# A change to a kernel

A Trainium2 kernel in Tile. Each change is traced through the code before it is run; then its result is given, and at the end why.

## The inputs

From the reference program:

~~~python
D_MODEL = 1024
BATCH = 1
SEQ = 256
DEPTH = 1
CHUNK = 64
N_ATTN_HEADS = 8
HEAD_DIM = 64
D_ATTN = N_ATTN_HEADS * HEAD_DIM
D_LRU = D_MODEL - D_ATTN
N_LRU_BLOCKS = 8
LRU_BLOCK = D_LRU // N_LRU_BLOCKS
CONV_WIDTH = 4
LRU_C = 8.0
N_IDX_HEADS = 8
IDX_DIM = 64
TOPK_MAX = 256
Q_BLOCK = 128
NUM_BUCKETS = 32
MAX_DISTANCE = 128
D_FF = 2816
N_MOD = 9
EPS = 1e-6
SPLIT_SIZES = (D_ATTN, D_ATTN, D_ATTN, N_IDX_HEADS * IDX_DIM, IDX_DIM, N_IDX_HEADS, D_LRU, D_LRU)
D_IN = sum(SPLIT_SIZES)
DEPTH_2 = 2
HGRN_WIDTH = D_MODEL // 4
HGRN_HEADS = HGRN_WIDTH // HEAD_DIM
HGRN_KEY_DIM = HEAD_DIM
HGRN_VAL_DIM = HEAD_DIM
HGRN_KEY_WIDTH = HGRN_HEADS * HGRN_KEY_DIM
HGRN_CHUNK = 64
ATTN_WIDTH = 3 * D_MODEL // 8
ATTN_HEADS = ATTN_WIDTH // HEAD_DIM
DILATED_PAIRS = ((128, 1), (512, 4), (2048, 16))
ATTN_BLOCK = 128
MAX_DISTANCE_2 = 2048
SSM_WIDTH = D_MODEL - HGRN_WIDTH - ATTN_WIDTH
SSM_HEADS = SSM_WIDTH // HEAD_DIM
SSM_GROUPS = 2
SSM_STATE = 128
SSM_CONV = 4
def setup_inputs(seed=0):
    out = dict(first_inputs(seed))
    for name, value in second_inputs(seed + 1).items():
        if name != "x":
            out[name + "_2"] = value
    return out
def setup_inputs(seed=0):
    import zlib
    import numpy as np
    out = dict(_drawn_inputs(seed))
    spreads = {}
    factors = {'lru_conv_b': 3.131,
     'lru_b_a': 8.0,
     'lru_b_i': 8.0,
     'hgrn_norm_w_2': 8.0,
     'q_norm_w_2': 8.0,
     'k_norm_w_2': 8.0,
     'rel_bias_2': 5.023,
     'ssm_conv_b_2': 3.081,
     'ssm_d_2': 8.0,
     'ssm_norm_w_2': 3.837,
     'ffn_norm_w_2': 8.0,
     'peer_w_query_2': 3.271,
     'peer_sub_keys_2': 3.271,
     'peer_down_2': 3.576,
     'peer_up_2': 3.219}
    for name, (base, spread) in spreads.items():
        noise = np.random.default_rng([zlib.crc32(name.encode()), seed]).standard_normal(out[name].shape)
        drawn = base * np.exp(spread * noise) if base else spread * noise
        out[name] = jnp.asarray(drawn.astype(out[name].dtype))
    for name, factor in factors.items():
        out[name] = (out[name] * factor).astype(out[name].dtype)
    return out
~~~

## The kernel

This version passes the check below. Parts that the changes do not touch are left out, as marked.

~~~python
import math
import numpy as np
import concourse.bass as bass
import concourse.tile as tile
from concourse import mybir
F32 = mybir.dt.float32
F32R = mybir.dt.float32r
F16 = mybir.dt.float16
I32 = mybir.dt.int32
U32 = mybir.dt.uint32
AF = mybir.ActivationFunctionType
ALU = mybir.AluOpType
# ... lines 13 to 44 left out
def constants():
# ... lines 46 to 48 left out
    after = (i[:, None] > i[None, :]).astype(np.float32)
# ... lines 50 to 68 left out
    for a, half in enumerate((64, 32, 16, 8, 4, 2, 1)):
# ... lines 70 to 82 left out
def layout(inp):
# ... lines 84 to 88 left out
    parts, at = [], 0
    def col(name, a):
# ... lines 91 to 93 left out
        parts.append(a)
        at += a.shape[1]
    col("bada", f["b_ada"][0])
    for n in ("ffn1_pre_g", "ffn1_post_g", "mix_pre_g", "mix_post_g", "ffn2_pre_g", "ffn2_post_g"):
# ... lines 98 to 130 left out
    for a, n in enumerate(("lru_w_a", "lru_w_i")):
# ... lines 132 to 135 left out
    for l in range(2):
# ... lines 137 to 152 left out
        row = np.concatenate([f["ssm_dt_bias_2"][l], f["ssm_a_log_2"][l], np.repeat(f["ssm_d_2"][l], 64),
                              f["ssm_norm_w_2"][l], np.tile(f["hgrn_norm_w_2"][l], 4)])
        o[f"rows{l}"] = row.reshape(1, -1)
    return {k: np.ascontiguousarray(v) for k, v in o.items()}
ROW = {"dtb": (0, 6), "alog": (6, 12), "d": (12, 396), "snorm": (396, 780), "hnorm": (780, 1036)}
def program(tc, I, out, dbg=None, stop=None):
    nc = tc.nc
    V, S, T, G = nc.vector, nc.scalar, nc.tensor, nc.gpsimd
# ... lines 161 to 163 left out
    cst = es.enter_context(tc.tile_pool(name="cst", bufs=1))
    ring = es.enter_context(tc.tile_pool(name="ring", bufs=4))
    tiny = es.enter_context(tc.tile_pool(name="tiny", bufs=4))
    mm = es.enter_context(tc.tile_pool(name="mm", bufs=4, space=PSUM))
    acc = es.enter_context(tc.tile_pool(name="acc", bufs=2, space=PSUM))
    dram = es.enter_context(tc.tile_pool(name="dram", bufs=1, space=bass.MemoryType.DRAM))
    def bank(name="b"):
        return mm.tile([128, 512], F32, name="mm", tag="mm")
    x = cst.tile([128, 2, 1024], F32, name="x")
    for tb in range(2):
# ... lines 174 to 179 left out
    ident, upto, after = (cpk[:, 128 * i:128 * i + 128] for i in range(3))
# ... lines 181 to 192 left out
        raw = ring.tile([128, 1024], F32, name="raw", tag="raw")
        nc.sync.dma_start(raw[:, :n], ap)
        return raw
    def split(raw, n=1024, at=None):
        if at is None:
            hi = ring.tile([128, 1024], F32R, name="whi", tag="whi", bufs=RING)
# ... lines 199 to 201 left out
        S.copy(hi[:, :n], raw[:, :n])
# ... lines 203 to 207 left out
        e.tensor_tensor(lo[:, :n], raw[:, :n], hi[:, :n].bitcast(F32), ALU.subtract)
# ... lines 209 to 211 left out
    def split_act(pool, src, n, name, bufs=1):
        hi = pool.tile([128, n], F32R, name=name + "h", bufs=bufs)
        lo = pool.tile([128, n], F32R, name=name + "l", bufs=bufs)
        S.copy(hi, src)
        V.tensor_tensor(lo, src, hi.bitcast(F32), ALU.subtract)
# ... lines 217 to 225 left out
        S.activation(scr, src, AF.Square, accum_out=ss)
        return ss
    hh = [cst.tile([128, 4, 256], F32R, name=f"hh{i}") for i in range(2)]
    hl = [cst.tile([128, 4, 256], F32R, name=f"hl{i}") for i in range(2)]
    def scoped(name):
        return tc.tile_pool(name=name, bufs=1, reuse_waits="tile")
    def put_parts(ps, tb, g, scale, shift, pool):
        c = slice(tb * 128, tb * 128 + 128)
        hi, lo = hh[g][:, :, c], hl[g][:, :, c]
        if scale is not None:
            h32 = pool.tile([128, 4, 128], F32, name="h32", bufs=3)
            if shift is None:
                V.tensor_tensor(h32, ps, scale[:, 4 * g:4 * g + 4, None].to_broadcast([128, 4, 128]), ALU.mult)
            else:
                for k in range(4):
                    q = 4 * g + k
                    if k < 2:
                        V.tensor_scalar(h32[:, k], ps[:, k], scale[:, q:q + 1], shift[:, q:q + 1], op0=ALU.mult, op1=ALU.add)
                    else:
                        S.activation(h32[:, k], ps[:, k], AF.Identity, bias=shift[:, q:q + 1], scale=scale[:, q:q + 1])
            ps = h32
        S.copy(hi, ps)
        V.tensor_tensor(lo, ps, hi.bitcast(F32), ALU.subtract)
    def norm_tb(tb, scale, shift, pool):
# ... lines 250 to 252 left out
        V.tensor_scalar(dg, ident, r, None, op0=ALU.mult)
        for g in range(2):
            ps = bank().rearrange("p (k n) -> p k n", k=4)
            for k in range(4):
                T.matmul(ps[:, k], x[:, tb, (4 * g + k) * 128:(4 * g + k + 1) * 128], dg, start=True, stop=True)
            put_parts(ps, tb, g, scale, shift, pool)
    def begin(update, scale, shift, values=None, spare=None):
        ws, pss = [], [None, None]
        if values is not None:
            aps, per, n = values
            at = [spare.tile([128, 1024], F32R, name=f"spare{p}") for p in "hl"]
            ws = [weights(ap, per * n) for ap in aps[:3]] + [weights(aps[3], per * n, at)]
        with scoped("norm") as pool:
            for tb in range(2):
                update(tb)
                norm_tb(tb, scale, shift, pool)
                if values is not None:
                    pss[tb] = bank()[:, :n]
                    proj_t1(pss[tb], ws, per, n, tb)
        return pss
    def hT(part, k, lo=0, n=256):
        return (hh if part == 0 else hl)[k // 4][:, k % 4, lo:lo + n]
# ... lines 275 to 280 left out
    def proj_t1(ps, ws, per, n, tb, c0=0):
        for c, w in enumerate(ws):
# ... lines 283 to 288 left out
    def rows_of(ys, parts, tb, held, first, last):
        c = slice(tb * 128, tb * 128 + 128)
        for k, (hi, lo) in held:
            ph, pl = parts(k)
            for p_, w_ in ((ph, hi), (ph, lo), (pl, hi)):
                for h in range(2):
                    w = slice(h * 512, h * 512 + 512)
                    T.matmul(ys[tb][:, h], p_[:, c], w_[:, w], start=k == first and p_ is ph and w_ is hi,
                             stop=k == last and p_ is pl)
    def bank2():
        return acc.tile([128, 2, 512], F32, name="b2", tag="y")
    def acc_pair():
        return [acc.tile([128, 2, 512], F32, name=f"y{tb}", tag="y") for tb in range(2)]
    class Weave:
        def __init__(self):
            self.live = []
        def add(self, *gens):
            self.live += gens
        def step(self, n=1):
            for _ in range(n):
                if self.live:
                    g = self.live.pop(0)
                    if next(g, 1) is None:
                        self.live.append(g)
        def drain(self):
            while self.live:
                self.step()
# ... lines 316 to 325 left out
        raw = load(I["wada"][j, k])
        V.scalar_tensor_tensor(mscr, raw, 1.0, sc, op0=ALU.mult, op1=ALU.mult, accum_out=modp[:, q:q + 1])
# ... lines 328 to 335 left out
    def pace(gen, rate):
        owed = 0.0
        while True:
            owed += rate
            while owed >= 1.0:
                owed -= 1.0
                next(gen, None)
            yield
# ... lines 344 to 347 left out
    def post_row(i, j, g, by, pool):
        V.scalar_tensor_tensor(pst[:, i], mod[:, j * 8:j * 8 + 8], by, colv(g), op0=ALU.mult, op1=ALU.mult)
        row = pool.tile([128, 1024], F32, name="mrow")
        for h in range(2):
            ps = bank()
            dg = pool.tile([128, 512], F32, name="mdiag", bufs=1)
            for k in range(4):
                V.tensor_scalar(dg[:, k * 128:(k + 1) * 128], ident, pst[:, i, 4 * h + k:4 * h + k + 1], None, op0=ALU.mult)
            T.matmul(ps, ones, dg, start=True, stop=True)
            S.copy(row[:, h * 512:(h + 1) * 512], ps)
        return row
    def residual(ys, row, pool):
        def update(tb):
# ... lines 361 to 363 left out
            V.scalar_tensor_tensor(scr, y, r, row, op0=ALU.mult, op1=ALU.mult)
# ... lines 365 to 370 left out
    def ffn(name, pool, scope, extra, row_of, first):
# ... lines 372 to 374 left out
        for f in range(NFF):
            if f < len(first):
                ps = first[f]
            else:
                ps = bank().rearrange("p (a n) -> p a n", a=2)
# ... lines 380 to 386 left out
            S.copy(hdh[:, f], hd)
            V.tensor_tensor(hdl[:, f], hd, hdh[:, f].bitcast(F32), ALU.subtract)
            if f >= len(first):
                next(extra)
                next(extra)
            if f == NFF - 3:
                row = row_of()
# ... lines 394 to 397 left out
        held = []
        for k in range(NFF):
            at = None
            if k >= NFF - TAIL:
                at = [tail.tile([128, 1024], F32R, name=f"tail{k}{p}") for p in "hl"]
            held.append((k, weights(dn[k], at=at)))
            next(extra)
            if at is None:
# ... lines 406 to 408 left out
        for tb in range(2):
            rows_of(ys, parts, tb, held, 0, NFF - 1)
        return ys, row, tail
# ... lines 412 to 415 left out
        V.tensor_scalar(t[1], t[0], 2.0, None, op0=ALU.add)
# ... lines 417 to 419 left out
        V.tensor_scalar(t[2], t[1], 1.0 / 19, None, op0=ALU.mult)
        for k in range(8, 0, -1):
            V.scalar_tensor_tensor(t[2], t[2], 1.0 / (2 * k + 1), t[1], op0=ALU.add, op1=ALU.mult)
        V.scalar_tensor_tensor(t[2], t[2], 1.0, t[0], op0=ALU.add, op1=ALU.mult)
        V.tensor_scalar(t[3], z, 0.0, None, op0=ALU.max)
        V.scalar_tensor_tensor(t[4], t[2], 2.0, t[3], op0=ALU.mult, op1=ALU.add)
        return t[4]
    def bias_rows(name, rel, oh, rows, heads, pool):
        w = pool.tile([rows, heads], F32, name="brel" + name)
        if rows > 32:
            V.memset(w, 1.0)
        nc.scalar.dma_start(w[:32], I[rel])
        o = pool.tile([rows, 512], F32, name="boh" + name)
        nc.scalar.dma_start(o, I[oh])
        ps = bank()
        T.matmul(ps[:heads], w, o, start=True, stop=True)
        r = pool.tile([heads, 384], F32, name="brow" + name)
        S.copy(r, ps[:heads, :384])
        d = dram.tile([heads, 128, 384], F32, name="bd" + name)
        nc.scalar.dma_start(d, r[:, None, :].to_broadcast([heads, 128, 384]))
        return d
    def bias_load(d, heads, pool):
        t = pool.tile([128, heads, 256], F32, name="bias")
        a = d[:]
        G.dma_start(t, bass.AP(tensor=a.tensor, offset=a.offset + 127, ap=[[383, 128], [128 * 384, heads], [1, 256]]))
        return t
    def attend(pool, tb, heads, qT, kT, bias, extra, PTs, rcs):
        nk = (tb + 1) * 128
        off = 256 - nk
        sm = pool.tile([128, heads], F32, name=f"sm{tb}")
# ... lines 450 to 464 stand in the diff
            V.tensor_scalar(nm[:, :, :n], nm[:, :, :n], -1.0, None, op0=ALU.mult)
            for a in range(2):
                for i in range(n):
                    h = 2 * (h0 + i) + a
                    S.activation(L[:, a, i, :nk], L[:, a, i, :nk], AF.Exp, bias=nm[:, a, i:i + 1], accum_out=sm[:, h:h + 1])
            yield
            for a in range(2):
                pt = bank().rearrange("p (i n) -> p i n", i=2)
                for i in range(n):
                    for sb in range(tb + 1):
                        c = slice(sb * 128, sb * 128 + 128)
                        T.transpose(pt[:, i, c], L[:, a, i, c], ident)
                S.copy(PT[:, 2 * h0 + a:2 * h0 + a + 2 * n - 1:2], pt[:, :n, :nk])
            yield
        rc = pool.tile([128, heads], F32, name=f"rc{tb}")
        V.reciprocal(rc, sm)
        PTs[tb], rcs[tb] = PT, rc
    def attend_v(tb, heads, PT, rc, v, o_sb):
        po = bank()
        for h in range(heads):
            for sb in range(tb + 1):
                T.matmul(po[:, h * 64:h * 64 + 64], PT[:, h, sb * 128:sb * 128 + 128], v[:, sb, h * 64:h * 64 + 64],
                         start=sb == 0, stop=sb == tb)
        V.tensor_tensor(o_sb.rearrange("p (h d) -> p h d", h=heads), po[:, :heads * 64].rearrange("p (h d) -> p h d", h=heads),
                        rc[:, :, None].to_broadcast([128, heads, 64]), ALU.mult)
    def rsqrt(pool, a, rows, w, name):
        y = pool.tile([rows, w], F32, name=name + "y")
        u = pool.tile([rows, w], F32, name=name + "u")
        yi, ui = y.bitcast(I32), u.bitcast(I32)
        V.tensor_scalar(ui, a.bitcast(I32), 1, None, op0=ALU.arith_shift_right)
        V.tensor_scalar(yi, ui, -1.0, float(0x5f3759df), op0=ALU.mult, op1=ALU.add)
        for _ in range(3):
# ... lines 497 to 500 left out
    def first_tiles(pool):
        with scoped("first") as p2:
            xT = p2.tile([128, 8, 256], F32, name="xT")
            for tb in range(2):
# ... lines 505 to 508 left out
                for g in range(2):
                    ps = bank().rearrange("p (k n) -> p k n", k=4)
                    for k in range(4):
                        T.matmul(ps[:, k], x[:, tb, (4 * g + k) * 128:(4 * g + k + 1) * 128], dg, start=True, stop=True)
                    S.copy(xT[:, 4 * g:4 * g + 4, tb * 128:tb * 128 + 128], ps)
            banks = [bank().rearrange("p (a n) -> p a n", a=2) for _ in range(4)]
            for _ in range(2):
                b2 = bank2()
                banks += [b2[:, u].rearrange("p (a n) -> p a n", a=2) for u in range(2)]
            for k in range(8):
                mod_col(1, k)
                mod_col(0, k)
                c = slice(k, k + 1)
                V.tensor_tensor(mod[:, 8 + k:9 + k], modp[:, 8 + k:9 + k], colv("bada")[:, 8 + k:9 + k], ALU.add)
                V.scalar_tensor_tensor(scl[:, 0, c], mod[:, 8 + k:9 + k], 1.0, colv("ffn1_pre_g")[:, c], op0=ALU.add, op1=ALU.mult)
                V.tensor_tensor(mod[:, c], modp[:, c], colv("bada")[:, c], ALU.add)
                h32 = p2.tile([128, 256], F32, name="h32", bufs=2)
                V.tensor_scalar(h32, xT[:, k], scl[:, 0, c], mod[:, c], op0=ALU.mult, op1=ALU.add)
                S.copy(hT(0, k), h32)
                V.tensor_tensor(hT(1, k), h32, hT(0, k).bitcast(F32), ALU.subtract)
                for u in range(2):
                    hi, lo = (v.rearrange("p (f a m) -> p f a m", a=2, m=128) for v in weights(I["ffn1_k"][k, u]))
                    for f in range(NEARLY // 2):
                        for a in range(2):
                            ps = banks[u * (NEARLY // 2) + f][:, a]
                            T.matmul(ps, hi[:, f, a], hT(0, k), start=k == 0 and a == 0, stop=False)
                            T.matmul(ps, hi[:, f, a], hT(1, k), start=False, stop=False)
                            T.matmul(ps, lo[:, f, a], hT(0, k), start=False, stop=k == 7 and a == 1)
            return banks
    def run_ffn(name, i, j0, js, post_g, nxt):
        with tc.tile_pool(name=name, bufs=1, reuse_waits="tile") as pool:
            first = first_tiles(pool) if name == "ffn1" else []
            more = mods_of(js)
            scope = ExitStack()
            ys, row, tail = ffn(name, pool, scope, pace(more, max(len(js) * 8.0 / 46, 0.25)), lambda: post_row(i, j0 + 2, post_g, 0.5, pool), first)
            for _ in more:
                pass
# ... lines 546 to 557 stand in the diff
            w.step(step)
    def begin_mix1(update, pool):
        pre_scale(1, 4, "mix_pre_g")
        return begin(update, scl[:, 1], mod[:, 24:32], ([I["win_v"][c] for c in range(4)], 2, 512), pool)
    def begin_ffn2(update, pool):
        pre_scale(2, 7, "ffn2_pre_g")
        begin(update, scl[:, 2], mod[:, 48:56])
    share[0] = SHARE_FFN1
    pv = run_ffn("ffn1", 0, 0, [2, 3, 4, 5], "ffn1_post_g", begin_mix1)
    say("x1", x)
    if stop == "x1":
        es0.close()
        es.close()
        return
    with tc.tile_pool(name="pre", bufs=1) as pre:
        bt1 = bias_rows("a", "rel1", "oh1", 32, 8, pre)
        bt2 = bias_rows("b", "rel2", "oh2", 33, 6, pre)
    def mixer1(pool, pv, nxt):
        v = pool.tile([128, 2, 512], F32, name="v")
        for tb in range(2):
            S.copy(v[:, tb], pv[tb])
# ... lines 579 to 585 stand in the diff
        xp = pool.tile([128, 4, 259], F32, name="xp")
        gl = pool.tile([128, 4, 256], F32, name="gl")
        G.memset(xp[:, :, 0:3], 0.0)
# ... lines 589 to 604 stand in the diff
            sp = softplus(pool, nlam, 4, "spl")
            sp8 = pool.tile([128, 2, 4], F32, name="sp8")
            V.tensor_scalar(sp8[:, 0], sp, -8.0, None, op0=ALU.mult)
            V.tensor_scalar(sp8[:, 1], sp, 4.0, None, op0=ALU.mult)
            yield
            for t in range(4):
                S.activation(xc[:, t], xp[:, t, 0:256], AF.Identity, bias=colv("lru_conv_b")[:, t:t + 1], scale=colv("lconv0")[:, t:t + 1])
                for j in range(1, 4):
                    V.scalar_tensor_tensor(xc[:, t], xp[:, t, j:j + 256], colv(f"lconv{j}")[:, t:t + 1], xc[:, t],
                                           op0=ALU.mult, op1=ALU.add)
                yield
            for t in range(4):
                ps = bank().rearrange("p (a n) -> p a n", a=2)
                for a in range(2):
                    T.matmul(ps[:, a], bd[:, a, t], xc[:, t], start=True, stop=True)
                S.activation(gr[:, t], ps[:, 0], AF.Sigmoid, bias=colv("lru_b_a")[:, t:t + 1])
                S.activation(gi[:, t], ps[:, 1], AF.Sigmoid, bias=colv("lru_b_i")[:, t:t + 1])
                V.tensor_tensor(gi[:, t], gi[:, t], xc[:, t], ALU.mult)
                if t % 2:
                    yield
            th = pool.tile([128, 4, 256], F32, name="th", tag="qi")
            for t in range(4):
                S.activation(th[:, t], gr[:, t], AF.Tanh, scale=sp8[:, 1, t:t + 1])
            for t in range(4):
                S.activation(gr[:, t], gr[:, t], AF.Exp, scale=sp8[:, 0, t:t + 1])
            S.activation(th, th, AF.Sqrt)
            yield
            for t in range(4):
                V.scalar_tensor_tensor(th[:, t], gr[:, t], 1.0, th[:, t], op0=ALU.add, op1=ALU.mult)
# ... lines 634 to 640 stand in the diff
            yield
            ps = bank()
            for t in range(4):
                T.matmul(ps[:, :256], ones, xc[:, t], start=t == 0, stop=t == 3)
            lr = pool.tile([128, 256], F32, name="lr")
            V.tensor_scalar(lr, ps[:, :256], 1.0 / 512, EPS, op0=ALU.mult, op1=ALU.add)
# ... lines 647 to 655 stand in the diff
                nk = (tb + 1) * 128
                for h0 in (0, 2):
                    pss = bank2().rearrange("p a (i n) -> p a i n", i=2)
                    for i in range(2):
                        for e in range(2):
                            r = slice(e * 64, e * 64 + 64)
                            T.matmul(pss[:, e, i, :nk], qi[r, h0 + i, tb * 128:tb * 128 + 128], ki[r, :nk], start=True, stop=True)
                    rlt = pool.tile([128, 2, 2, 256], F32, name="rl", tag="lg", bufs=2)
                    S.activation(rlt[:, :, :, :nk], pss[:, :, :, :nk], AF.Relu)
                    a = am[tb]
                    for e in range(2):
                        for i in range(2):
                            h = 2 * (h0 + i) + e
                            g = wT[:, tb, h:h + 1]
                            if h == 0:
                                V.tensor_scalar(a[:, :nk], rlt[:, e, i, :nk], g, None, op0=ALU.mult)
                            else:
                                V.scalar_tensor_tensor(a[:, :nk], rlt[:, e, i, :nk], g, a[:, :nk], op0=ALU.mult, op1=ALU.add)
                    yield
            for tb in range(2):
                nk = (tb + 1) * 128
                a = am[tb]
                V.memset(a[0:64, nk - 64:nk], FILL)
                m8 = pool.tile([128, 8], F32, name="m8", bufs=2)
                for u in range(8):
                    V.max(m8, a[:, :nk])
                    V.match_replace(a[:, :nk], m8, a[:, :nk], TAKEN)
# ... lines 683 to 712 stand in the diff
            yield
            scr = pool.tile([128, 512], F16, name="atscr", bufs=2)
            r = rstd_of(sumsq(o, 512, scr), 512)
            dg = pool.tile([128, 128], F32, name="adg", bufs=2)
            V.tensor_scalar(dg, ident, r, None, op0=ALU.mult)
            yield
            ps = bank().rearrange("p (k n) -> p k n", k=4)
            for kk in range(4):
                T.matmul(ps[:, kk], o[:, kk * 128:(kk + 1) * 128], dg, start=True, stop=True)
# ... lines 722 to 736 stand in the diff
            rows_of(ys, parts, tb, held, 4, 3)
        nxt(residual(ys, row, pool), pool)
    share[0] = SHARE_MIX1
    with tc.tile_pool(name="mix1", bufs=1, reuse_waits="tile") as pool:
        mixer1(pool, pv, begin_ffn2)
    say("x2", x)
    if stop == "x2":
        es0.close()
        es.close()
        return
    def begin_mix2(l):
        def go(update, pool):
            return begin(update, colv(f"attn_norm{l}"), None, ([I[f"win2_t{l}0"][c] for c in range(4)], 2, 512), pool)
        return go
    share[0] = 0.0
    pv = run_ffn("ffn2", 2, 6, [8], "ffn2_post_g", begin_mix2(0))
    es0.close()
    say("x3", x)
    if stop == "x3":
        es.close()
        return
    def mixer2(l, pool, pv, nxt):
        tk = pool.tile([128, 2, 1280], F32, name="tk")
        hv, hg, av, sz = tk[:, :, 0:256], tk[:, :, 256:512], tk[:, :, 512:896], tk[:, :, 896:1280]
        for tb in range(2):
            S.copy(hv[:, tb], pv[tb][:, 0:256])
            S.activation(hg[:, tb], pv[tb][:, 256:512], AF.Silu)
        bias2 = bias_load(bt2, 6, pool)
        lev = pool.tile([128, 8, 128], I32, name="lev")
        G.dma_start(lev.rearrange("p a n -> p (a n)"), I["lev"].rearrange("p a n -> p (a n)"))
        sel = pool.tile([12, 6, 128], F32, name="sel")
# ... lines 768 to 770 left out
        def row(n):
# ... lines 772 to 774 left out
        hq = pool.tile([128, 2, 256], F32, name="hq")
        fg = pool.tile([128, 2, 256], F32, name="fg")
        aq = pool.tile([128, 3, 256], F32, name="aq")
        ak = pool.tile([128, 3, 256], F32, name="ak")
# ... lines 779 to 786 left out
        def tokens(c, n, step, put):
            pss = [bank()[:, :n] for _ in range(2)]
            for i in range(4):
                ws = [weights(I[f"win2_t{l}{c}"][i], 2 * n)]
                for tb in range(2):
                    proj_t1(pss[tb], ws, 2, n, tb, i)
                if i < 3:
                    w.step(step)
            for tb in range(2):
                put(tb, pss[tb])
            w.step(step)
        halves = (64, 32, 16, 8, 4, 2, 1, 0, 128)
        def level_z(half):
            if half == 0:
                return hq, hk
            Z = pool.tile([128, 2, 256], F32, name="Z", bufs=3)
            if half == 128:
                for t in range(2):
                    V.tensor_scalar(Z[:, t, 0:128], b[:, t, 0:128], b[:, t, 127:128], -1.0, op0=ALU.subtract, op1=ALU.mult)
# ... lines 806 to 808 left out
                V.tensor_tensor(Z[:, :, 128:256], Z[:, :, 128:256], hq[:, :, 128:256], ALU.mult)
            else:
# ... lines 811 to 815 left out
                V.tensor_tensor(zb[:, :, 0], mid, bb[:, :, 0], ALU.subtract)
                V.tensor_tensor(zb[:, :, 1], bb[:, :, 1], mid, ALU.subtract)
                S.activation(Z, Z, AF.Exp)
                V.tensor_tensor(zb[:, :, 0], zb[:, :, 0], view(hk)[:, :, 0], ALU.mult)
                V.tensor_tensor(zb[:, :, 1], zb[:, :, 1], view(hq)[:, :, 1], ALU.mult)
            return Z, Z
        def level_a(a, half, qs, ks):
            pss = bank2().rearrange("p a (b t n) -> p a b t n", b=2, t=2)
            for t in range(2):
                for tb in range(1 if half == 128 else 2):
                    cs = slice(tb * 128, tb * 128 + 128)
                    cq = slice(128, 256) if half == 128 else cs
                    for p in range(2):
                        r = slice(p * 64, p * 64 + 64)
                        T.matmul(pss[:, p, tb, t], ks[r, t, cs], qs[r, t, cq], start=True, stop=True)
            if half == 128:
                S.copy(A[:, :, 2], pss[:, :, 0])
            else:
                V.copy_predicated(A[:, :, 0:2].rearrange("p a b t n -> p a (b t) n"),
                                  lev[:, None, a:a + 1].to_broadcast([128, 2, 4, 128]),
                                  pss.rearrange("p a b t n -> p a (b t) n"))
        def hgrn():
            if l == 1:
                e = [pool.tile([128, 2], F32, name=f"lb{i}") for i in range(5)]
                V.tensor_tensor(e[2], colv("hlb0"), colv("hlb1"), ALU.max)
                for i in range(2):
                    V.tensor_tensor(e[i], colv(f"hlb{i}"), e[2], ALU.subtract)
# ... lines 843 to 848 left out
                V.tensor_tensor(e[3], e[3], e[0], ALU.subtract)
                V.tensor_scalar(e[4], e[3], -1.0, 1.0, op0=ALU.mult, op1=ALU.add)
                for t in range(2):
                    V.tensor_scalar(fg[:, t], fg[:, t], e[4][:, t:t + 1], e[3][:, t:t + 1], op0=ALU.mult, op1=ALU.add)
            V.tensor_scalar(hk, fg, -1.0, 1.0, op0=ALU.mult, op1=ALU.add)
            S.activation(fg, fg, AF.Ln)
            for t in range(2):
                for tb in range(2):
                    c = slice(tb * 128, tb * 128 + 128)
                    V.tensor_tensor_scan(b[:, t, c], ones, fg[:, t, c], 0.0, ALU.mult, ALU.add)
# ... lines 859 to 861 left out
            for a, half in enumerate(halves):
# ... lines 863 to 866 left out
            for tb in range(2):
                ps = bank()
# ... lines 869 to 875 left out
                S.copy(o, ps[:, :256])
# ... lines 877 to 882 left out
                V.tensor_tensor(o, o, row("hnorm"), ALU.mult)
                V.tensor_tensor(mix[tb][:, 0:256], o, hg[:, tb], ALU.mult)
                yield
        PT, rc = [None, None], [None, None]
        def dilated():
            ps = bank()
            sq = pool.tile([128, 6, 256], F32, name="sq", tag="prT1")
            for i, s in enumerate((aq, ak)):
# ... lines 891 to 901 left out
            for i in range(0, 6, 2):
                ps = bank()
                for u in range(2):
                    s = (aq if i + u < 3 else ak)[:, (i + u) % 3]
# ... lines 906 to 909 left out
            w.add(attend(pool, 0, 6, aq, ak, bias2, None, PT, rc), attend(pool, 1, 6, aq, ak, bias2, None, PT, rc))
# ... lines 911 to 913 left out
        py = []
        def mamba():
            dt = softplus(pool, zt.rearrange("p a h -> p (a h)"), 12, "spd").rearrange("p (a h) -> p a h", a=2)
            na = pool.tile([128, 6], F32, name="na")
            S.activation(na, row("alog"), AF.Exp)
# ... lines 919 to 923 left out
            for h in range(7):
                prev = la
                if h < 6:
                    la = []
                    for tb in range(2):
                        t = pool.tile([128, 128], F32, name=f"la{tb}", bufs=2)
                        V.tensor_scalar(t, after, dta[:, tb, h:h + 1], None, op0=ALU.mult)
                        la.append(t)
                if h > 0:
                    ps = bank()
# ... lines 934 to 939 left out
                    Ws.append(W)
# ... lines 941 to 944 left out
            for g in range(2):
                ps = bank()
# ... lines 947 to 950 left out
                S.copy(t[:, 1], ps[:, 128:256])
                V.tensor_tensor(t[:, 2], ps[:, 256:384], upto, ALU.mult)
                bc.append(t)
                yield
            for tb in range(2):
                ps = bank()
                for t in range(3):
                    T.transpose(ps[:, t * 128:t * 128 + 128], xc[:, t, tb * 128:tb * 128 + 128], ident)
                S.copy(xt[:, tb], ps[:, :384])
                V.tensor_tensor(yd[tb], xt[:, tb], row("d"), ALU.mult)
                yield
            py.extend(bank() for _ in range(2))
# ... lines 963 to 975 left out
        def mamba_end(tb):
# ... lines 977 to 981 left out
            for g in range(2):
                S.activation(s2[:, g * 192:g * 192 + 192], y[:, g * 192:g * 192 + 192], AF.Square, accum_out=ss[:, g:g + 1])
            r = rstd_of(ss, 192, 2)
            for g in range(2):
                c = slice(g * 192, g * 192 + 192)
                V.scalar_tensor_tensor(mix[tb][:, 640 + g * 192:832 + g * 192], y[:, c], r[:, g:g + 1], row("snorm")[:, c],
                                       op0=ALU.mult, op1=ALU.mult)
        def put_mix(tb, k0, n):
            ps = bank().rearrange("p (k n) -> p k n", k=4)
            for k in range(n):
                T.transpose(ps[:, k], mix[tb][:, (k0 + k) * 128:(k0 + k + 1) * 128], ident)
            c = slice(tb * 128, tb * 128 + 128)
            for g in range(2):
                lo, hi = max(k0, 4 * g), min(k0 + n, 4 * g + 4)
                if lo < hi:
                    p, u = ps[:, lo - k0:hi - k0], slice(lo - 4 * g, hi - 4 * g)
                    S.copy(hh[g][:, u, c], p)
                    V.tensor_tensor(hl[g][:, u, c], p, hh[g][:, u, c].bitcast(F32), ALU.subtract)
        def conv(t):
            S.activation(xc[:, t], xb[:, t, 0:256], AF.Identity, bias=colv(f"sconvb{l}")[:, t:t + 1], scale=colv(f"sconv{l}0")[:, t:t + 1])
            for j in range(1, 4):
                V.scalar_tensor_tensor(xc[:, t], xb[:, t, j:j + 256], colv(f"sconv{l}{j}")[:, t:t + 1], xc[:, t],
                                       op0=ALU.mult, op1=ALU.add)
        def convs():
            for t in range(7):
                while t >= len(ready):
                    yield
                conv(t)
                yield
            S.activation(xc, xc, AF.Silu)
# ... lines 1012 to 1022 stand in the diff
            S.copy(av[:, tb], ps[:, 0:384])
        tokens(1, 390, 2, put_av)
        w.add(convs(), mamba())
# ... lines 1026 to 1032 stand in the diff
                yield
            attend_v(0, 6, PT[0], rc[0], av, mix[0][:, 256:640])
            while PT[1] is None:
                yield
            attend_v(1, 6, PT[1], rc[1], av, mix[1][:, 256:640])
        w.add(values())
        while PT[1] is None or len(w.live) > 1:
            w.step()
        for tb in range(2):
            put_mix(tb, 0, 2)
            put_mix(tb, 2, 3)
        ys = acc_pair()
        def parts(k):
            return hT(0, k), hT(1, k)
        for k in range(5):
            held = [(k, weights(I[f"wout2_{l}"][k]))]
            for tb in range(2):
                rows_of(ys, parts, tb, held, 0, 7)
                w.step(2)
        w.drain()
        held = [(k, weights(I[f"wout2_{l}"][k])) for k in range(5, 8)]
        for tb in range(2):
            mamba_end(tb)
        for tb in range(2):
            put_mix(tb, 5, 3)
            rows_of(ys, parts, tb, held, 0, 7)
        say(f"mix{l}a", mix[0])
        say(f"mix{l}b", mix[1])
        nxt(plain(ys), pool)
    def topk_steps(l, pool, keep):
        qT = pool.tile([128, 8, 256], F32, name="qT")
        sk = pool.tile([128, 256], F32, name="sk")
        G.dma_start(sk, I[f"skeys{l}"])
        for hp in range(4):
            ps = bank().rearrange("p (a n) -> p a n", a=2)
# ... lines 1068 to 1070 left out
            S.copy(qT[:, 2 * hp:2 * hp + 2], ps)
# ... lines 1072 to 1075 left out
        for tb in range(2):
            sv = pool.tile([128, 8, 2, 16], F32, name="sv", bufs=2)
            si = pool.tile([128, 8, 2, 16], U32, name="si", bufs=2)
            for hp in range(4):
                ps = bank()
                for a in range(2):
                    T.matmul(ps[:, a * 256:a * 256 + 256], qT[:, 2 * hp + a, tb * 128:tb * 128 + 128], sk, start=True, stop=True)
                s = pool.tile([128, 4, 128], F32, name="s", bufs=3)
                S.copy(s.rearrange("p a n -> p (a n)"), ps)
# ... lines 1085 to 1117 left out
            for h in range(8):
                for kk in range(16):
                    scr = pool.tile([128, 50], F32, name="cscr", bufs=2)
                    V.scalar_tensor_tensor(scr, iota[:, 0:50], pf[:, h, kk:kk + 1], code[:, h], op0=ALU.is_equal, op1=ALU.mult,
                                           accum_out=ch[:, h * 16 + kk:h * 16 + kk + 1])
                    if kk % 8 == 7:
                        yield
            g = pool.tile([128, 8, 16], F32, name="gate", bufs=2)
            V.tensor_tensor(g, top, top[:, :, 0:1].to_broadcast([128, 8, 16]), ALU.subtract)
# ... lines 1127 to 1131 left out
            ps = bank()
# ... lines 1133 to 1143 left out
            V.tensor_tensor(gT[:, 1, c], gT[:, 0, c], g16, ALU.subtract)
            V.tensor_copy(gT[:, 0, c], g16)
            yield
    def peer(l, nxt):
        with ExitStack() as st:
# ... lines 1149 to 1158 left out
            next(steps)
# ... lines 1160 to 1162 left out
            def gates():
                for t0 in range(0, 256, 4):
                    ps = bank().rearrange("p (t n) -> p t n", t=4)
# ... lines 1166 to 1174 left out
                    for u in range(2):
# ... lines 1176 to 1180 left out
                        if m < half:
                            S.activation(store[u][:, m:, t0:t0 + 4], ps[:, :, u * half + m:(u + 1) * half].rearrange("p t n -> p n t"),
                                         AF.Copy, scale=1.0 / GATE_SCALE)
# ... lines 1184 to 1188 left out
            for n in range(0, 128, 2):
                ps = bank().rearrange("p (a n) -> p a n", a=2)
# ... lines 1191 to 1202 left out
                if picking:
                    for _ in range(TOPK_STEP):
                        if next(steps, 1) is not None:
# ... lines 1206 to 1215 left out
                else:
                    paid += groups
                    while paid >= 1.0:
                        paid -= 1.0
                        next(gs, 1)
            for _ in gs:
                pass
# ... lines 1223 to 1227 left out
            parts = [[c0.tile([128, 2, 256], F32R, name=f"c{p}") for p in "hl"], [hh[0], hl[0]], [hh[1], hl[1]]]
# ... lines 1229 to 1231 left out
            for i, (n, m) in enumerate(groups):
                if n == 0:
                    cp.close()
                    p2.close()
                    tail = st.enter_context(tc.tile_pool(name="uptail", bufs=1, reuse_waits="tile"))
                last = i == len(groups) - 1
                if last:
                    ch, cl = (tail.tile([128, 4, 256], F32R, name=f"c{p}") for p in "hl")
# ... lines 1240 to 1243 left out
                S.copy(ch, c)
                V.tensor_tensor(cl, c, ch.bitcast(F32), ALU.subtract)
                for a in range(m):
                    at = [tail.tile([128, 1024], F32R, name=f"tail{a}{p}") for p in "hl"] if last else None
                    held.append(((i, a), weights(I[f"pup{l}"][n + a], at=at)))
# ... lines 1249 to 1256 left out
        for tb in range(2):
# ... lines 1258 to 1291 left out
~~~

## The check

Each version is built for the chip and then run in the instruction-level simulator with its race detector on. The run must end, and the outputs must be finite and agree with the reference within bounds. A version can fail by a data race, a semaphore race, a deadlock, NaN or inf, wrong values, a read of memory that it has not written, or a refusal by the build. The simulator fills memory that was never written with NaN and refuses most reads of bytes that still belong to an earlier tile. Tile gives a tile its slot at its first write; tiles of one tag take their slots in the order in which the code first writes them, while other ready work may be reordered; a deadlock over slots is found when the kernel is built.

## Change 1, to the kernel above

~~~diff
--- before.py
+++ after.py
@@ -450,15 +450,17 @@
         PT = pool.tile([128, heads, nk], F32, name=f"prT{tb}", tag=f"prT{tb}")
         for h0 in range(0, heads // 2, 2):
             n = min(2, heads // 2 - h0)
-            pss = bank2().rearrange("p a (i n) -> p a i n", i=2)
+            pss = [bank().rearrange("p (i n) -> p i n", i=2) for _ in range(2)]
             for i in range(n):
                 for a in range(2):
                     r = slice(a * 64, a * 64 + 64)
-                    T.matmul(pss[:, a, i, :nk], qT[r, h0 + i, tb * 128:tb * 128 + 128], kT[r, h0 + i, :nk], start=True, stop=True)
+                    T.matmul(pss[a][:, i, :nk], qT[r, h0 + i, tb * 128:tb * 128 + 128], kT[r, h0 + i, :nk], start=True, stop=True)
             L = pool.tile([128, 2, 2, 256], F32, name="lg", bufs=2)
             nm = pool.tile([128, 2, 2], F32, name="nm", bufs=2)
             Lv = L[:, :, :n, :nk]
-            V.tensor_tensor(Lv, pss[:, :, :n, :nk], bias[:, 2 * h0:2 * h0 + 2 * n, off:].rearrange("p (i a) n -> p a i n", a=2), ALU.add)
+            bv = bias[:, 2 * h0:2 * h0 + 2 * n, off:].rearrange("p (i a) n -> p a i n", a=2)
+            for a in range(2):
+                V.tensor_tensor(Lv[:, a], pss[a][:, :n, :nk], bv[:, a], ALU.add)
             if extra is not None:
                 V.tensor_tensor(Lv, Lv, extra[:, None, None, :nk].to_broadcast([128, 2, n, nk]), ALU.add)
             V.tensor_reduce(nm[:, :, :n], Lv, axis=AX.X, op=ALU.max)
@@ -546,12 +548,14 @@
             got = nxt(residual(ys, row, tail), tail)
             scope.close()
             return got
-    def tiles_f(ap, t, w, step, put):
+    def tiles_f(ap, t, w, tick, put, step=1):
         for a in range(0, len(t), 2):
             ps = bank().rearrange("p (a n) -> p a n", a=2)
             m = min(2, len(t) - a)
             for b in range(m):
                 proj_f(ps[:, b], [v.rearrange("p (k m) -> p k m", k=8) for v in weights(ap[t[a + b]])])
+                if tick is not None:
+                    next(tick)
                 if b < m - 1:
                     w.step(step)
             put(a, m, ps[:, :m])
@@ -579,7 +583,7 @@
         bias1 = bias_load(bt1, 8, pool)
         bd = pool.tile([128, 2, 4, 128], F32, name="lrubd")
         G.dma_start(bd.rearrange("p a b m -> p (a b m)"), I["lru_bd"])
-        qi = pool.tile([128, 4, 256], F32, name="qi")
+        qi = pool.tile([128, 4, 256], F32, name="qi", tag="qi")
         ki = pool.tile([128, 256], F32, name="ki")
         q = pool.tile([128, 4, 256], F32, name="q")
         k = pool.tile([128, 4, 256], F32, name="k")
@@ -589,16 +593,14 @@
         wT = pool.tile([128, 2, 8], F32, name="wT")
         lru = pool.tile([128, 4, 256], F32, name="lru")
         xc = pool.tile([128, 4, 256], F32, name="xc")
-        gr = pool.tile([128, 4, 256], F32, name="gr")
-        gi = pool.tile([128, 4, 256], F32, name="gi")
+        gr = pool.tile([128, 4, 256], F32, name="gr", tag="gr")
+        gi = pool.tile([128, 4, 256], F32, name="gi", tag="gi")
+        lp = []
         am = [pool.tile([128, 256], F32, name=f"sc{tb}") for tb in range(2)]
         w = Weave()
         more = mods_of([6, 7])
         ap = I["win_f"]
         mg = colv("merge_g")
-        def gemv():
-            for _ in more:
-                yield
         def recur():
             nlam = pool.tile([128, 4], F32, name="nlam")
             V.tensor_scalar(nlam, colv("lru_lambda"), -1.0, None, op0=ALU.mult)
@@ -634,7 +636,6 @@
                 V.tensor_tensor(gi[:, t], gi[:, t], th[:, t], ALU.mult)
                 V.tensor_tensor_scan(lru[:, t], gr[:, t], gi[:, t], 0.0, ALU.mult, ALU.add)
                 yield
-        def recur_end():
             S.activation(gl, gl, AF.Gelu_apprx_tanh)
             V.tensor_tensor(lru, lru, gl, ALU.mult)
             S.activation(xc, lru, AF.Square)
@@ -647,9 +648,10 @@
             lr = rsqrt(pool, lr, 128, 256, "lrn")
             for t in range(4):
                 V.scalar_tensor_tensor(lru[:, t], lru[:, t], mg[:, 4 + t:5 + t], lr, op0=ALU.mult, op1=ALU.mult)
-            S.copy(hh[1], lru)
-            V.tensor_tensor(hl[1], lru, hh[1].bitcast(F32), ALU.subtract)
-            yield
+            for u, tag in enumerate(("gr", "gi")):
+                lp.append(pool.tile([128, 4, 256], F32R, name=f"lp{u}", tag=tag))
+            S.copy(lp[0], lru)
+            V.tensor_tensor(lp[1], lru, lp[0].bitcast(F32), ALU.subtract)
         def pick():
             rl = {}
             for tb in range(2):
@@ -683,30 +685,29 @@
                     if u % 2:
                         yield
                 V.tensor_scalar(a[:, :nk], a[:, :nk], TAKEN, OUT, op0=ALU.not_equal, op1=ALU.mult)
-        tiles_f(ap, range(13, 17), w, 1, lambda t, m, ps: S.copy(xp[:, t:t + m, 3:259], ps))
-        w.add(recur())
-        tiles_f(ap, range(0, 4), w, 1, lambda t, m, ps: S.activation(qi[:, t:t + m], ps, AF.Copy, scale=0.125))
-        tiles_f(ap, range(4, 5), w, 1, lambda t, m, ps: S.copy(ki[:, None], ps))
+        PT = [None, None]
+        rc = [None, None]
+        tick = pace(more, 0.6)
+        tiles_f(ap, range(0, 4), w, tick, lambda t, m, ps: S.activation(qi[:, t:t + m], ps, AF.Copy, scale=0.125))
+        tiles_f(ap, range(4, 5), w, tick, lambda t, m, ps: S.copy(ki[:, None], ps))
         ps = bank()
         proj_f(ps[:8, :256], [u[:, :64].rearrange("p (k m) -> p k m", k=8) for u in weights(I["win_w"], 64)])
         wi = pool.tile([8, 256], F32, name="wi")
         S.activation(wi, ps[:8, :256], AF.Copy, scale=8.0 ** -0.5)
-        w.step(1)
+        row = post_row(1, 5, "mix_post_g", 1.0, pool)
         ps = bank()
         for tb in range(2):
             T.transpose(ps[:, tb * 8:tb * 8 + 8], wi[:, tb * 128:tb * 128 + 128], ident[:8, :8])
         S.copy(wT.rearrange("p a b -> p (a b)"), ps[:, :16])
-        w.add(pick(), gemv())
-        tiles_f(ap, range(5, 9), w, 3, lambda t, m, ps: S.activation(q[:, t:t + m], ps, AF.Copy, scale=0.125))
-        tiles_f(ap, range(9, 13), w, 3, lambda t, m, ps: S.copy(k[:, t:t + m], ps))
+        w.add(pick())
+        tiles_f(ap, range(13, 17), w, tick, lambda t, m, ps: S.copy(xp[:, t:t + m, 3:259], ps))
+        w.add(recur())
+        tiles_f(ap, range(17, 21), w, tick, lambda t, m, ps: S.copy(gl[:, t:t + m], ps), 2)
+        tiles_f(ap, range(5, 9), w, tick, lambda t, m, ps: S.activation(q[:, t:t + m], ps, AF.Copy, scale=0.125), 2)
+        tiles_f(ap, range(9, 13), w, tick, lambda t, m, ps: S.copy(k[:, t:t + m], ps), 2)
         w.drain()
-        PT = [None, None]
-        rc = [None, None]
-        row = post_row(1, 5, "mix_post_g", 1.0, pool)
         w.add(attend(pool, 0, 8, q, k, bias1, am[0], PT, rc), attend(pool, 1, 8, q, k, bias1, am[1], PT, rc))
-        tiles_f(ap, range(17, 21), w, 3, lambda t, m, ps: S.copy(gl[:, t:t + m], ps))
-        w.add(recur_end())
-        w.drain()
+        w.step(2)
         def values(tb):
             o = pool.tile([128, 512], F32, name=f"at{tb}")
             attend_v(tb, 8, PT[tb], rc[tb], v, o)
@@ -722,15 +723,20 @@
             put_parts(ps, tb, 0, mg, None, pool)
             yield
         def parts(kk):
+            if kk >= 4:
+                return lp[0][:, kk - 4], lp[1][:, kk - 4]
             return hT(0, kk), hT(1, kk)
         ys = acc_pair()
-        w.add(values(0), values(1))
         for kk in range(4, 8):
             held = [(kk, weights(I["wout"][kk]))]
             for tb in range(2):
                 rows_of(ys, parts, tb, held, 4, 3)
-                w.step(1)
+                w.step(2)
         w.drain()
+        w.add(values(0), values(1))
+        w.drain()
+        for _ in more:
+            pass
         at = [pool.tile([128, 1024], F32R, name=f"last{p}") for p in "hl"]
         held = [(kk, weights(I["wout"][kk], at=at if kk == 3 else None)) for kk in range(4)]
         for tb in range(2):
@@ -1012,11 +1018,11 @@
             ready.append("x")
             yield
         ready = []
-        tiles_f(ap, range(0, 2), w, 0, lambda t, m, ps: S.activation(hq[:, t:t + m], ps, AF.Copy, scale=0.125))
-        tiles_f(ap, range(2, 4), w, 0, lambda t, m, ps: S.activation(fg[:, t:t + m], ps, AF.Sigmoid))
+        tiles_f(ap, range(0, 2), w, None, lambda t, m, ps: S.activation(hq[:, t:t + m], ps, AF.Copy, scale=0.125), 0)
+        tiles_f(ap, range(2, 4), w, None, lambda t, m, ps: S.activation(fg[:, t:t + m], ps, AF.Sigmoid), 0)
         w.add(hgrn())
-        tiles_f(ap, range(4, 7), w, 1, lambda t, m, ps: S.copy(aq[:, t:t + m], ps))
-        tiles_f(ap, range(7, 10), w, 1, lambda t, m, ps: S.copy(ak[:, t:t + m], ps))
+        tiles_f(ap, range(4, 7), w, None, lambda t, m, ps: S.copy(aq[:, t:t + m], ps), 1)
+        tiles_f(ap, range(7, 10), w, None, lambda t, m, ps: S.copy(ak[:, t:t + m], ps), 1)
         w.add(dilated())
         def put_av(tb, ps):
             V.tensor_tensor(zt[:, tb], ps[:, 384:390], row("dtb"), ALU.add)
@@ -1026,7 +1032,7 @@
         def put_xb(t, m, ps):
             S.copy(xb[:, t:t + m, 3:259], ps)
             ready.extend(range(m))
-        tiles_f(ap, range(10, 17), w, 3, put_xb)
+        tiles_f(ap, range(10, 17), w, None, put_xb, 3)
         tokens(2, 384, 3, lambda tb, ps: S.activation(sz[:, tb], ps, AF.Silu))
         def values():
             while PT[0] is None:
~~~

### Trace

1. Hunks in order.
 - `attend`: the paired tile from `bank2()` (pool `acc`, tag `y`) becomes two `bank()` tiles (pool `mm`, 4 slots); the bias add splits into two.
 - `tiles_f`: new `tick` argument; `step` moves last.
 - `mixer1` tiles: explicit tags `qi`, `gr`, `gi`; new list `lp`; `gemv` goes.
 - `recur`: absorbs `recur_end`; its result goes to `lp` tiles under tags `gr`/`gi` instead of `hh[1]`/`hl[1]`.
 - Main order: qi, ki, wi, `post_row`, wT, pick, xp, recur, gl, q, k, attend.
 - `parts`: kk>=4 reads `lp`; `values` runs after the first half of the wout loop; `more` is drained late.
 - `mixer2`: calls follow the new signature.

2. `attend`, shapes. `bank()` gives [128,512], rearranged to [128,2,256]. For 8 heads h0 is 0 and 2 with n=2; for 6 heads h0=2 gives n=1. The add reads `pss[a][:, :n, :nk]`, [128,n,nk]; `bv[:, a]` is [128,n,nk] because the rearrange puts a first; `Lv[:, a]` matches. At tb=0, off=128 and nk=128, so the bias slice is 128 wide. Each add has one PSUM input and one SBUF input, so the rule in the Trainium skill's "PSUM" page of at most one PSUM tensor for VectorE holds. Both halves of `Lv` are written before the `tensor_reduce`.

3. Do the two row tiles share a bank? `r` is partitions 0-63 for a=0 and 64-127 for a=1, so the matmuls sit in different row tiles, and the "PSUM" page says such writes into one bank collide. `pss[0]` and `pss[1]` are two live tiles of a pool whose tile fills a 2 KiB bank, so each row tile keeps its own bank. i=0 and i=1 share a bank but also a row tile, use disjoint columns, and each is a lone `start=True, stop=True` product that nothing accumulates on later.

4. Can `mm` with 4 slots deadlock? In `mixer1`, `attend` runs after `w.drain()`, beside `rows_of`, which takes no `mm` bank. A step needs two banks, both read by the adds in that step; `pt` is copied out before its step yields. No bank of `attend` crosses a yield.
 `mixer2` is tighter: `tokens` holds two banks over `w.step`, `tiles_f` one, and mamba's `py` two for long. Worst case is tokens 2 + py 2, then `pss[0]` waits. The tokens banks end by their own later matmuls and `put`, which need weights and `hh`, not `pss`; that work can be scheduled ahead while `pss` waits. With tiles_f 1 + py 2 + `pss[0]`, `pss[1]` waits; `pss[0]` is freed by its own a=0 add, independent of `pss[1]`. The lines where `py` is written are left out. No printed line makes a holder wait on `pss`.

5. Tag `lg`, bufs=2. Order of first writes: L of attend 0, L of attend 1, then the transposes of attend 0 (banks taken earlier than its next `pss`), then its next L. A third L needs the first one's transposes, whose `pt` tiles are first written earlier in tag order. No cycle.

6. `tiles_f` calls. New order is `(ap, t, w, tick, put, step=1)`. `mixer1` passes `tick` then the lambda, then 2 where wanted; `mixer2` passes None, put, and 0, 1 or 3. All printed calls line up. `pace` loops for ever and uses `next(gen, None)`, so `next(tick)` cannot stop. Tiles: 4+1+4+4+4+4 = 21, so 12.6 units are owed; the rest is run by `for _ in more: pass` before `nxt`, whose `pre_scale(2, 7, ...)` consumes them.

7. `post_row(1, 5, ...)` now runs early. It reads `mod` columns of j=5; `run_ffn("ffn1", ..., [2, 3, 4, 5], ...)` exhausted its own `more` before returning. `row` is read only in `residual`. It closes there.

8. Tag `qi`: `th` takes the slot of `qi`. Could `th` be written in code before pick's last read of `qi`? pick is added, then tiles 13-16 run with step 1: a=0 gives one step after b=0 and one after put, a=2 the same, four in all. pick yields once per (tb, h0), so those four steps emit all four blocks of `qi` matmuls. `recur` is added only afterwards, so every `qi` access precedes `th` in code.

9. `recur` reads `gl` now. Its yields: 1 after sp8, 4 conv, 2 gates, 1 after Sqrt, 4 in the scan loop, 12 in total; `S.activation(gl, gl, AF.Gelu_apprx_tanh)` comes in its 13th step. Tiles 17-20 with step 2 give 2 steps, put of gl[0:2], 2, 2, put of gl[2:4], 2. So gl is complete after at most 6 steps of the weave, split with pick. `gl` is written in code well before the Gelu. `xp` is fully put before `w.add(recur())`, and its pad by `G.memset`.

10. `lp` under `gr` and `gi`. `gr` is last read by `V.tensor_tensor_scan(lru[:, t], gr[:, t], gi[:, t], ...)` at t=3, and so is `gi`; both come before the `lp` tiles' first writes. [128,4,256] F32R has the same 4 KiB per partition, so no growth. `S.copy(lp[0], lru)` writes all of it, then the subtract fills `lp[1]` from SBUF inputs at equal partitions. Nothing asks for `gr` or `gi` again.
 Who appends before `parts` reads? `w.drain()` precedes attend and the wout loop, so recur has ended. `lp[0][:, kk - 4]` is [128,256] for kk 4..7; `p_[:, c]` gives 128 columns, F32R as `hT` did.

11. Was the removed `hh[1]` write needed elsewhere? recur now overlaps the q and k projections, which still read `hh[1]` as the normalized input, so leaving it alone is what they need. `put_parts(ps, tb, 0, mg, None, pool)` writes `hh[0]`, read by `parts` for kk 0..3, after all `tiles_f` calls; the later `begin` rewrites both.

12. Accumulators. `ys = acc_pair()` takes both slots of tag `y` while attend is live. Does anything then ask for `bank2`? attend no longer does, pick is drained, and `attend_v` and values use `bank()`. The open groups start at kk=4 and stop at kk=3, in banks no other matmul enters. Steps: 2 plus 4*2*2 = 16, against two attends of five steps; `w.drain()` follows and then values sees `PT` and `rc` set. In `mixer2`, `acc_pair` comes after the loop that waits for `PT[1]`.

13. Weighing. No fault was met. The riskiest change is the two-bank score tile in `mm` beside mamba's long-held `py`, closed by the adds reading each `pss[a]` in the same step; next is `lp` in the `gr`/`gi` slots, closed by the scan loop preceding it. What remains is left-out lines of mamba and a slot cycle there. The forecast is a pass.

Verdict before the run: it passes the check (chance of passing: 82 in 100).

### Result

The version passed the check.

## Why change 1 passed

A near version deadlocked:

~~~text
DeadlockException: Deadlock detected!
Tile b2_3482 (needed by I-3483, InstMatmult from kernel.py::457) is waiting for a slot of tag 'y' of pool 'acc' (bufs=2); all of that tag's slots are held by y0_3442, y1_3443.
Tile whi_3839 (needed by I-3841, InstTensorCopy from kernel.py::202) is waiting for a slot of tag 'whi' (without tag= or offset=, a tile's tag is its name) of pool 'ring' (bufs=3); all of that tag's slots are held by whi_3673, whi_3679, whi_3685.
[cut]
~~~

From that version to this one:

~~~diff
--- before.py
+++ after.py
@@ -451,13 +451,15 @@
         for h0 in range(0, heads // 2, 2):
             n = min(2, heads // 2 - h0)
-            pss = bank2().rearrange("p a (i n) -> p a i n", i=2)
+            pss = [bank().rearrange("p (i n) -> p i n", i=2) for _ in range(2)]
             for i in range(n):
                 for a in range(2):
                     r = slice(a * 64, a * 64 + 64)
-                    T.matmul(pss[:, a, i, :nk], qT[r, h0 + i, tb * 128:tb * 128 + 128], kT[r, h0 + i, :nk], start=True, stop=True)
+                    T.matmul(pss[a][:, i, :nk], qT[r, h0 + i, tb * 128:tb * 128 + 128], kT[r, h0 + i, :nk], start=True, stop=True)
             L = pool.tile([128, 2, 2, 256], F32, name="lg", bufs=2)
             nm = pool.tile([128, 2, 2], F32, name="nm", bufs=2)
             Lv = L[:, :, :n, :nk]
-            V.tensor_tensor(Lv, pss[:, :, :n, :nk], bias[:, 2 * h0:2 * h0 + 2 * n, off:].rearrange("p (i a) n -> p a i n", a=2), ALU.add)
+            bv = bias[:, 2 * h0:2 * h0 + 2 * n, off:].rearrange("p (i a) n -> p a i n", a=2)
+            for a in range(2):
+                V.tensor_tensor(Lv[:, a], pss[a][:, :n, :nk], bv[:, a], ALU.add)
             if extra is not None:
                 V.tensor_tensor(Lv, Lv, extra[:, None, None, :nk].to_broadcast([128, 2, n, nk]), ALU.add)
~~~

The easiest place to break is slot supply while `ys = acc_pair()` is live. That call takes both slots of tag `y` in pool `acc` (bufs=2), and the `ys` tiles are freed only after the last `rows_of` for kk 0..3. Those products need `values`, which needs `PT`, which `attend` makes. In this version `attend` is still being stepped inside the kk 4..7 loop by `w.step(2)`, after `acc_pair()`.

The line that keeps it right is `pss = [bank().rearrange("p (i n) -> p i n", i=2) for _ in range(2)]`. The scores come from pool `mm`, whose slots go free once each `pss[a]` has been read by its add, and `rows_of` takes none of them.

The near version kept `pss = bank2()...`, a tile of tag `y`. Its message shows the ring: `b2_3482`, needed by I-3483, a matmul, waits while `y0_3442, y1_3443` hold all of tag `y`. The ys tiles cannot end before the attention that `b2_3482` feeds. The `whi_3839` wait is likely a consequence: later weight tiles queue behind held ones. The deciding rule is in the message and the printed code: a tile waits for a slot of its tag, and a circle of such waits is refused at build.

On a chip. No chip run of this version is shown, and a pass in the simulator leaves that open.

The trace in hindsight. The forecast was right. Step 12 decided it: both `y` slots are taken while attend is live, and "attend no longer does" ask for `bank2`. Step 8's count of four steps, by which every `qi` access precedes `th`, stands. Step 9 is false in one number: `recur` has 13 yields, not 12 in total, since one more follows `S.activation(xc, lru, AF.Square)`. Twelve of them come before the Gelu, so the Gelu is in the 13th step as stated, and the 6 steps for `gl` stand too. Step 4 rested on left-out lines for `py` in `mixer2`; the pass settles that doubt for the build, and the simulator's run settles the `lp` slots for the checker. Step 13 ranked the `mixer2` banks above the `acc` ring, which the near version shows was the live danger.

To carry over. When a generator is moved to run after a long-lived accumulator pair is taken, check that none of its PSUM tiles share the pair's tag, if the pair can end only after that generator's results.
